# A change to a kernel

A Trainium2 kernel in raw Bass. Each change is traced through the code before it is run; then its result is given, and at the end why.

## The inputs

From the reference program:

~~~python
D_MODEL = 1024
BATCH = 1
SEQ = 512
DEPTH = 2
HEAD_DIM = 64
BLOCK = 128
EPS = 1e-6
FOX_HEADS = 4
MLA_HEADS = 4
MLA_Q_RANK = 256
MLA_KV_RANK = 128
MLA_NOPE_DIM = 64
MLA_ROPE_DIM = 32
MLA_V_DIM = 64
ROPE_THETA = 10000.0
SWA_HEADS = 4
SWA_KV_HEADS = 2
WINDOW = 128
DSA_HEADS = 4
DSA_IDX_HEADS = 8
DSA_IDX_DIM = 32
DSA_TOPK_MAX = 256
N_ALIBI = SWA_HEADS + DSA_HEADS
N_EXPERTS = 16
N_GROUPS = 4
EXPERTS_PER_GROUP = N_EXPERTS // N_GROUPS
TOP_K_EXPERTS = 2
D_EXPERT = 256
IN_SIZES = (
    FOX_HEADS * HEAD_DIM, FOX_HEADS * HEAD_DIM, FOX_HEADS * HEAD_DIM, FOX_HEADS,
    MLA_Q_RANK, MLA_KV_RANK, MLA_ROPE_DIM,
    SWA_HEADS * HEAD_DIM, SWA_KV_HEADS * HEAD_DIM, SWA_KV_HEADS * HEAD_DIM,
    DSA_HEADS * HEAD_DIM, HEAD_DIM, HEAD_DIM,
    DSA_IDX_HEADS * DSA_IDX_DIM, DSA_IDX_DIM, DSA_IDX_HEADS,
)
N_IN = sum(IN_SIZES)
D_MIX = FOX_HEADS * HEAD_DIM + MLA_HEADS * MLA_V_DIM + SWA_HEADS * HEAD_DIM + DSA_HEADS * HEAD_DIM
def setup_inputs(seed: int = 0) -> dict:
    key = jax.random.key(seed)
    ks = jax.random.split(key, 24)
    f32 = jnp.float32
    nrm = lambda k, shape, s: jax.random.normal(k, shape, f32) * s
    D = D_MODEL
    return {
        'x': nrm(ks[0], (BATCH, SEQ, D), 1.0),
        'c': nrm(ks[1], (BATCH, D), 1.0),
        'w_ada': nrm(ks[2], (DEPTH, D, 6 * D), 0.5 * D ** -0.5),
        'b_ada': nrm(ks[3], (DEPTH, 6 * D), 0.02),
        'g_norm1': 1.0 + nrm(ks[4], (DEPTH, D), 0.02),
        'w_in': nrm(ks[5], (DEPTH, D, N_IN), D ** -0.5),
        'b_forget': 1.0 + nrm(ks[6], (DEPTH, FOX_HEADS), 0.1),
        'g_q_mla': 1.0 + nrm(ks[7], (DEPTH, MLA_Q_RANK), 0.02),
        'w_q_up': nrm(ks[8], (DEPTH, MLA_Q_RANK, MLA_HEADS * (MLA_NOPE_DIM + MLA_ROPE_DIM)), MLA_Q_RANK ** -0.5),
        'g_kv_mla': 1.0 + nrm(ks[9], (DEPTH, MLA_KV_RANK), 0.02),
        'w_kv_up': nrm(ks[10], (DEPTH, MLA_KV_RANK, MLA_HEADS * (MLA_NOPE_DIM + MLA_V_DIM)), MLA_KV_RANK ** -0.5),
        'sinks': nrm(ks[11], (DEPTH, SWA_HEADS), 0.5),
        'w_out': nrm(ks[12], (DEPTH, D_MIX, D), D_MIX ** -0.5),
        'g_norm2': 1.0 + nrm(ks[13], (DEPTH, D), 0.02),
        'w_router': nrm(ks[14], (D, N_EXPERTS), D ** -0.5),
        'b_router': nrm(ks[15], (N_EXPERTS,), 0.01),
        'w_gate': nrm(ks[16], (DEPTH, N_EXPERTS, D, D_EXPERT), D ** -0.5),
        'w_up': nrm(ks[17], (DEPTH, N_EXPERTS, D, D_EXPERT), D ** -0.5),
        'w_down': nrm(ks[18], (DEPTH, N_EXPERTS, D_EXPERT, D), D_EXPERT ** -0.5),
        'g_final': 1.0 + nrm(ks[19], (D,), 0.02),
    }
def setup_inputs(seed=0):
    import zlib
    import numpy as np
    out = dict(_drawn_inputs(seed))
    spreads = {}
    factors = {'g_norm1': 2.819,
     'b_forget': 3.225,
     'g_q_mla': 8.0,
     'g_kv_mla': 4.598,
     'g_final': 8.053,
     'sinks': 8.0}
    for name, (base, spread) in spreads.items():
        noise = np.random.default_rng([zlib.crc32(name.encode()), seed]).standard_normal(out[name].shape)
        drawn = base * np.exp(spread * noise) if base else spread * noise
        out[name] = __import__('jax').numpy.asarray(drawn.astype(out[name].dtype))
    for name, factor in factors.items():
        out[name] = (out[name] * factor).astype(out[name].dtype)
    return out
~~~

## The kernel

This version passes the check below. Parts that the changes do not touch are left out, as marked.

~~~python
import concourse.bass as bass
from concourse import mybir
import numpy as np
F32 = mybir.dt.float32
I32 = mybir.dt.int32
ALU = mybir.AluOpType
ACT = mybir.ActivationFunctionType
AX = mybir.AxisListType
P = 128
SEQ, D, DEPTH = 512, 1024, 2
TT = SEQ // P
KT = D // P
HD = 64
HEADS = 4
# ... lines 15 to 17 left out
NOPE, ROPE = 64, 32
# ... lines 19 to 22 left out
SIZES = [256, 256, 256, 4, 256, 128, 32, 256, 128, 128, 256, 64, 64, 256, 32, 8]
NAMES = ["aq", "ak", "av", "af", "bcq", "bckv", "bkr", "cq", "ck", "cv", "dq", "dk", "dv", "dqi", "dki", "dwi"]
OFF = {n: int(sum(SIZES[:i])) for i, n in enumerate(NAMES)}
N_IN = sum(SIZES)
CHUNKS = [("dq", 384), ("dqi", 296), ("bcq", 384), ("aq", 384), ("ak2", 388), ("cq", 384), ("cv", 128)]
CHUNK_AT = [OFF["dq"], OFF["dqi"], OFF["bcq"], OFF["aq"], OFF["aq"] + 384, OFF["cq"], OFF["cv"]]
SLOTS, SLOT = 2, 8 * 388
ADA = 256
ADA_SLOT = KT * ADA
OWN, NEXT = 4 * D // ADA, 2 * D // ADA
MODS = OWN + NEXT
MAX_TILES = NE + 8
# ... lines 35 to 43 stand in the diff
    return 0, P * (i + 1)
def idx_jobs(i):
    return [(("idx", i, h), "act") for h in range(IDX_HEADS)]
def mod_jobs(*chunks):
    return [(("mod", j), "dve") for j in chunks]
def h2_jobs(i):
    return [(("h2", i, 0), "act"), (("h2", i, 1), "dve")]
# ... lines 51 to 70 stand in the diff
        jobs += [(("T", u), "act" if u % 2 else "dve")]
# ... lines 72 to 109 left out
        at = n if n < 4 else 6 + n - 4
        rows[0, at] = -8 * s * pos
        rows[1, at] = 8 * s
    for at in (4, 5, 10):
# ... lines 114 to 121 left out
def trunk(nc, x_in, c_in, w_ada, b_ada, g_norm1, w_in, b_forget, g_q_mla, w_q_up, g_kv_mla, w_kv_up, sinks,
# ... lines 123 to 129 left out
    tok = sb("tok", TT, D)
    qA, kA = sb("qA", 4, SEQ), sb("kA", 4, SEQ)
    qB, kB = sb("qB", 4, SEQ), sb("kB", 4, SEQ)
    qC, kC = sb("qC", 4, SEQ), sb("kC", 2, SEQ)
    qD, kD = sb("qD", 4, SEQ), sb("kD", SEQ)
    vA, vB, vC, vD = sb("vA", TT, 260), sb("vB", TT, 256), sb("vC", TT, 128), sb("vD", TT, 64)
# ... lines 136 to 138 left out
    wq_n, wq_r, wq_s = sb("wq_n", 2, 256), sb("wq_r", 2, 128), sb("wq_s", 2, 128)
    wk_n, wk_v = sb("wk_n", 256), sb("wk_v", 256)
# ... lines 141 to 143 left out
    gtB = sb("gtB", D)
    modT = sb("modT", 48)
    biasT = sb("biasT", 48)
    bada = sb("bada", P)
    ada_acc = sb("ada_acc", 2, ADA)
    vecT = sb("vecT", 20)
    scaleT = sb("scaleT", 16)
    small = sb("small", 256)
    cT = small[:, 0:8]
    cact = small[:, 8:16]
    ss = small[:, 16:20]
    rstd = small[:, 20:24]
    sinkb = small[:, 24:28]
    nsink = small[:, 28:32]
    brt = small[:, 32:48]
    bfg = small[:, 48:49]
    epsc = small[:, 49:50]
# ... lines 161 to 168 left out
    iota, before, token = route[:, 0:P], route[:, P:2 * P], route[:, 2 * P:2 * P + TT]
    ints = nc.alloc_sbuf_tensor("ints", [P, 128], I32)
# ... lines 171 to 176 left out
    next_i = ints[:, 76:76 + DEPTH]
    wr = sb("wr", KT, NE)
    wkr = sb("wkr", KT, 2 * ROPE)
# ... lines 180 to 210 left out
    sem = nc.alloc_semaphore
# ... lines 212 to 224 stand in the diff
    psum_filled, act_drained, dve_drained = sem("psum_filled"), sem("act_drained"), sem("dve_drained")
    dve_step, act_step = sem("dve_step"), sem("act_step")
    squares_ready, root_ready, xhat_ready = sem("squares_ready"), sem("root_ready"), sem("xhat_ready")
    relu_used, topk_done = sem("relu_used"), sem("topk_done")
    cq_squared, latents_ready, krope_ready = sem("cq_squared"), sem("latents_ready"), sem("krope_ready")
    qrope_ready, scales_ready = sem("qrope_ready"), sem("scales_ready")
# ... lines 231 to 235 left out
    rows2_ready, rows2_stored = sem("rows2_ready"), sem("rows2_stored")
# ... lines 237 to 241 left out
    gu_filled, silu_ready, hidden_ready = sem("gu_filled"), sem("silu_ready"), sem("hidden_ready")
    down_filled, y_taken = sem("down_filled"), sem("y_taken")
    y_stored = [sem(f"y_stored{n}") for n in range(2)]
    choice_landed = [sem(f"choice_landed{n}") for n in range(TT)]
    sp_passed, pool_passed, dve_passed, pe_passed = [sem(f"{e}_passed") for e in ("sp", "pool", "dve", "pe")]
    last_of_layer = sem("combined")
    combined = last_of_layer
    first_layer_sem, last_layer_sem = small_landed, last_of_layer
    jobs = plan()
# ... lines 251 to 259 left out
    def wait_filled(eng, name):
        eng.wait_ge(psum_filled, index[name] + 1)
    def wait_drained(eng, name):
        eng.wait_ge(act_drained if drainer[name] == "act" else dve_drained, ordinal[name])
# ... lines 264 to 266 left out
    def slot(n, cols):
        at = (n % SLOTS) * SLOT
        return wbuf[:, at:at + KT * cols].rearrange("p (k n) -> p k n", k=KT)
    def ada_slot(j):
        at = KT * D + (j % 2) * ADA_SLOT
        return wbuf[:, at:at + ADA_SLOT].rearrange("p (k n) -> p k n", k=KT)
    def first_slot(j):
        if j % 4 < 2:
            return ada_slot(j % 4)
        return (qB, kB)[j % 4 - 2][:, :, :].rearrange("p h n -> p (h n)").rearrange("p (k n) -> p k n", k=KT)
    def mod_col(j):
        return (2 * D // P + j * (ADA // P)) % 48
    wo = wbuf[:, 0:KT * D].rearrange("p (k n) -> p k n", k=KT)
# ... lines 280 to 284 left out
    chunk_last_job = ["kvD", "kiwi", "ckv", ("kA", 0), ("vA", 3), "kC", "vC"]
    last_unit = len(UNITS) - 1
# ... lines 287 to 294 stand in the diff
              squares_ready: 2 * TT, root_ready: 2 * TT, xhat_ready: TT, relu_used: 3 * IDX_HEADS, topk_done: 3,
              cq_squared: 3, latents_ready: 1, krope_ready: 2, qrope_ready: 1, scales_ready: 2, nsink_ready: 1,
# ... lines 297 to 300 left out
    for landed in choice_landed:
        totals[landed] = 32
    def pair_totals(pairs):
        return {gu_landed[0]: pairs * 32, gu_landed[1]: pairs * 32, d_landed[0]: pairs * 16, d_landed[1]: pairs * 16,
                idx_ready: pairs * 2, xg_landed[0]: pairs * 16, xg_landed[1]: pairs * 16, xt_filled: pairs * 4,
# ... lines 306 to 312 stand in the diff
        def _(pool):
            nc.gpsimd.memset(ones[:, :], 1.0).then_inc(consts_set, 1)
            nc.gpsimd.memset(epsc, EPS).then_inc(consts_set, 1)
# ... lines 316 to 364 left out
        def _(act):
            step = [0]
            def link(ins):
# ... lines 368 to 379 stand in the diff
                    last = nc.scalar.activation(dst, src, ACT.Copy)
                last.then_inc(act_drained, 1)
# ... lines 382 to 398 stand in the diff
                                         bias=modT[:, k:k + 1], scale=scaleT[:, k:k + 1]).then_inc(act_drained, 1)
                for m in range(2):
                    drain_pair(("qD", m), qD, m)
# ... lines 402 to 468 left out
                def modulate2(dst, src, k):
                    return nc.scalar.activation(dst, src, ACT.Identity, bias=modT[:, 24 + k:25 + k],
                                                scale=scaleT[:, 8 + k:9 + k])
                def h2_half(i):
                    wait_filled(act, ("h2", i, 0))
# ... lines 474 to 480 stand in the diff
                        .then_inc(act_drained, 1)
                spread("gt1")
                for i in range(TT):
# ... lines 484 to 490 stand in the diff
                spread("gt2")
# ... lines 492 to 495 left out
                with act.Fori(0, pairs) as pair:
# ... lines 497 to 500 left out
                        last.then_inc(xt_act, 1)
# ... lines 502 to 514 stand in the diff
            def link(ins):
# ... lines 516 to 525 stand in the diff
                return nc.vector.scalar_tensor_tensor(out=out, in0=slot[:, k, :], scalar=cact[:, k:k + 1], in1=out,
                                                      op0=ALU.mult, op1=ALU.add)
            def rank(dst, src, tmp):
                link(nc.vector.memset(dst, 0.0))
                G = src.shape[1]
                for j in range(4):
                    for lo, hi, op in ((0, j, ALU.is_gt), (j + 1, 4, ALU.is_ge)):
                        if lo < hi:
# ... lines 534 to 557 stand in the diff
                        dve.wait_ge(ada_landed[j % 2], 16 * (j // 2 + 1))
                    ins = ada_step(ada_acc[:, j % 2, :], ada_slot(j), k)
# ... lines 560 to 563 left out
                def mod_chunk(j):
                    for k in range(KT):
                        mod_step(j, k)
                def mod_drain(j):
                    at = mod_col(j)
# ... lines 569 to 584 stand in the diff
                wait_filled(dve, "kiwi")
# ... lines 586 to 588 left out
                wait_filled(dve, "wiT")
                nc.vector.tensor_scalar(wi, bank("wiT")[:, 0:32].rearrange("p (i h) -> p i h", i=TT),
                                        (IDX_HEADS * IDX_DIM) ** -0.5, None, ALU.mult).then_inc(dve_drained, 1)
                wait_drained(dve, "wiT")
                for i in range(1, TT):
                    at, w = P * (i * (i + 1) // 2 - 1), P * (i + 1)
                    sc = score[:, 0:w]
                    for h in range(IDX_HEADS):
# ... lines 597 to 608 left out
                        link(nc.vector.match_replace(sc, max8, sc, TAKEN))
# ... lines 610 to 623 stand in the diff
                nc.vector.tensor_scalar(fg[0], fg[1], -8.0, None, ALU.mult).then_inc(forget_ready, 1)
                dve.wait_ge(forget_ready, 1)
                nc.vector.tensor_scalar(fg[1], fg[1], 8.0, None, ALU.mult).then_inc(forget_ready, 1)
# ... lines 627 to 629 left out
                for m in range(2):
                    nc.vector.scalar_tensor_tensor(out=cqT[:, m, :], in0=cqT[:, m, :], scalar=vecT[:, 16 + m:17 + m],
# ... lines 632 to 637 stand in the diff
                wait_filled(dve, "qBs")
                nc.vector.tensor_tensor(rope2, bank("qBs")[:, :], sinT, ALU.mult).then_inc(dve_drained, 1)
                wait_drained(dve, "qBs")
                dve.wait_ge(krope_ready, 2)
                for h in range(HEADS):
                    s = slice(32 * h, 32 * h + 32)
# ... lines 644 to 651 stand in the diff
# ... lines 652 to 698 left out
                diagonals(0, modT[:, 16:24])
# ... lines 700 to 706 stand in the diff
# ... lines 707 to 711 left out
                for i in range(TT):
# ... lines 713 to 727 left out
                    if i > 0:
# ... lines 729 to 735 stand in the diff
                    if i == TT - 2:
                        diagonals(1, modT[:, 40:48])
                mod_drain(MODS - 2)
# ... lines 739 to 843 left out
                for i in range(TT):
                    dve.wait_ge(choice_landed[i], 32)
                    for c, y in enumerate((tok[:, i, :], hT[:, 2 * i:2 * i + 2, :].rearrange("p a n -> p (a n)"))):
# ... lines 847 to 862 stand in the diff
                return nc.tensor.matmul(dst, lhsT, rhs, start=first, stop=last)
# ... lines 864 to 880 left out
            nc.tensor.transpose(banks[7][:, 0:16], bada[0:16, :], ident[0:16, 0:16]).then_inc(first_turned, 1)
            pe.wait_ge(first_used, NEXT)
            for j in range(2 * NEXT):
# ... lines 884 to 889 stand in the diff
                    wait_bank(pe, ("mod", j))
# ... lines 891 to 908 stand in the diff
                wait_drained(pe, "kvD")
# ... lines 910 to 915 stand in the diff
# ... lines 916 to 919 left out
                pe.wait_ge(win_landed[2], 16)
                for m in range(2):
# ... lines 922 to 931 stand in the diff
                project(("kA", 0), 3, 256, P)
# ... lines 933 to 940 stand in the diff
                        last = mm(bank(("vA", i))[:, 0:260], hT[:, k, i * P:(i + 1) * P], slot(4, 388)[:, k, 128:388],
# ... lines 942 to 952 left out
                pe.wait_ge(win_landed[5], 16)
# ... lines 954 to 959 stand in the diff
                    for k in range(KT):
                        last = mm(bank("vC")[:, i * P:(i + 1) * P], hT[:, k, i * P:(i + 1) * P], slot(6, 128)[:, k, :],
# ... lines 962 to 968 stand in the diff
                features("qBs", P, lambda k: wq_s[:, k, :], cqT, 2)
# ... lines 970 to 972 left out
                for m in range(2):
                    wait_bank(pe, ("vB", m))
                    for j in range(2):
# ... lines 976 to 983 stand in the diff
# ... lines 984 to 1134 left out
                pe.sem_inc(layer_end, 1)
                pe.wait_ge(layer_go, l + 1)
        @block.sync
# ... lines 1138 to 1229 stand in the diff
                def store_rows(i):
                    sp.wait_ge(rows2_ready, i + 1)
                    sp.dma_start(norm_rows2[i * P:(i + 1) * P, :], tok[:, i, :]).then_inc(rows2_stored, 16)
# ... lines 1233 to 1254 left out
                with sp.Fori(1, pairs) as pair:
# ... lines 1256 to 1261 left out
                    for s in range(2):
                        sp.wait_ge(down_filled, pair * 4 + (2 * s + 2))
# ... lines 1264 to 1279 stand in the diff
            for i in range(TT):
                sp.wait_ge(fin_rows, i + 1)
                sp.dma_start(out.rearrange("b (i p) d -> p (b i) d", p=P)[:, i, :], tok[:, i, :]).then_inc(stored, 16)
# ... lines 1283 to 1299 left out
~~~

## The check

Each version is built for the chip and then run in the instruction-level simulator with its race detector on. The run must end, and the outputs must be finite and agree with the reference within bounds. A version can fail by a data race, a semaphore race, a deadlock, NaN or inf, wrong values, a read of memory that it has not written, or a refusal by the build. The simulator fills memory that was never written with NaN and refuses most reads of bytes that still belong to an earlier tile.

## Change 1, to the kernel above

~~~diff
--- before.py
+++ after.py
@@ -35,9 +35,10 @@
 OTHERS = MAX_TILES - NE
 GROUPS = "ABCD"
 UNITS = [(g, i, h) for g in GROUPS for i in range(TT) for h in range(HEADS)]
-STEPS = [(j, k) for j in range(6, OWN) for k in range(KT)]
+WITH_UNITS = 12
+STEPS = [(j, k) for j in range(WITH_UNITS, OWN) for k in range(KT)]
 STEP_AT = {u: STEPS[len(STEPS) * u // len(UNITS):len(STEPS) * (u + 1) // len(UNITS)] for u in range(len(UNITS))}
-MOD_AT = {next(u for u in range(len(UNITS)) if (j, KT - 1) in STEP_AT[u]) + 2: j for j in range(6, OWN - 1)}
+MOD_AT = {next(u for u in range(len(UNITS)) if (j, KT - 1) in STEP_AT[u]) + 2: j for j in range(WITH_UNITS, OWN - 1)}
 def keys(g, i):
     if g == "C":
         return (0, P) if i == 0 else ((i - 1) * P, 2 * P)
@@ -51,20 +52,21 @@
 def plan():
     jobs = [("bias", "act")]
     jobs += [(("h1", k), "act" if k % 2 else "dve") for k in range(KT)]
-    jobs += [(("qD", m), "act") for m in range(2)] + [("kvD", "act")]
+    jobs += [(("qD", m), "act") for m in range(2)] + [("kvD", "act")] + mod_jobs(0, 1)
     jobs += [(("qi", m), "dve") for m in range(2)] + [("kiwi", "dve"), ("vDT", "act"), ("wiT", "dve")]
+    jobs += mod_jobs(2, 3)
     jobs += idx_jobs(1)
     jobs += [(("cq", m), "act") for m in range(2)] + [("ckv", "act")]
     jobs += idx_jobs(2)
-    jobs += [("kr", "act")] + mod_jobs(0, 1)
+    jobs += [("kr", "act")] + mod_jobs(4, 5)
     jobs += [(("qA", m), "act") for m in range(2)] + [(("kA", 0), "act")]
     jobs += idx_jobs(3)
-    jobs += [(("kA", 1), "act")] + mod_jobs(2, 3)
+    jobs += [(("kA", 1), "act")] + mod_jobs(6, 7)
     jobs += [(("vA", i), "act") for i in range(TT)] + [("afT", "act"), ("ssq", "act"), ("ssk", "act")]
-    jobs += [(("qC", m), "act") for m in range(2)] + [("kC", "act"), ("vC", "act")]
+    jobs += [(("qC", m), "act") for m in range(2)] + [("kC", "act")] + mod_jobs(8, 9) + [("vC", "act")]
     jobs += [(("qBn", m), "act") for m in range(2)] + [("qBr", "dve"), ("qBs", "dve")]
     jobs += [(("kBn", m), "act") for m in range(2)] + [(("vB", m), "act") for m in range(2)]
-    jobs += mod_jobs(4, 5)
+    jobs += mod_jobs(10, 11)
     n = len(UNITS)
     jobs += [(("S", u), "dve") for u in range(3)]
     for u in range(n):
@@ -212,13 +214,14 @@
     consts_landed, consts_set = sem("consts_landed"), sem("consts_set")
     layer_passed = sem("layer_passed")
     layer_end, layer_go, stored = sem("layer_end"), sem("layer_go"), sem("stored")
-    c_ready, next_ready, first_bias_ready = sem("c_ready"), sem("next_ready"), sem("first_bias_ready")
+    c_landed, c_ready, next_ready, first_bias_ready = sem("c_landed"), sem("c_ready"), sem("next_ready"), sem("first_bias_ready")
     first_ada_landed, first_bada_landed = [sem(f"first_ada_landed{n}") for n in range(4)], sem("first_bada_landed")
+    first_small_landed = sem("first_small_landed")
     first_used, first_filled, first_turned, first_mod = sem("first_used"), sem("first_filled"), sem("first_turned"), sem("first_mod")
-    first_step = sem("first_step")
-    fin_squares, fin_root, fin_rstd, fin_rows = sem("fin_squares"), sem("fin_root"), sem("fin_rstd"), sem("fin_rows")
+    first_step, first_squares, first_root = sem("first_step"), sem("first_squares"), sem("first_root")
+    first_rows, first_scaled = sem("first_rows"), sem("first_scaled")
+    fin_rows = sem("fin_rows")
     small_landed, nsink_ready = sem("small_landed"), sem("nsink_ready")
-    bada_landed = sem("bada_landed")
     ada_landed, ada_used = [sem(f"ada_landed{n}") for n in range(2)], sem("ada_used")
     win_landed = [sem(f"win_landed{n}") for n in range(len(CHUNKS))]
     rope_landed, wout_landed = sem("rope_landed"), sem("wout_landed")
@@ -287,8 +290,8 @@
     def pairs_of(eng):
         eng.wait_ge(routed, 1)
         return eng.value_load(pairs_i[0:1, 0:1], min_val=NE // 2, max_val=MAX_TILES // 2)
-    CONSTS, SMALLS = 14, 19
-    totals = {small_landed: SMALLS * 16, ada_used: MODS, bada_landed: 32,
+    CONSTS, SMALLS = 13, 19 + 2 + SLOTS
+    totals = {small_landed: SMALLS * 16, ada_used: MODS,
               ada_landed[0]: MODS // 2 * 16, ada_landed[1]: MODS // 2 * 16,
               rope_landed: 32, wout_landed: 16,
               psum_filled: len(jobs), act_drained: count["act"], dve_drained: count["dve"],
@@ -306,7 +309,7 @@
                 xt_act: pairs * 2 + 2, xt_dve: pairs * 2 + 2, gu_filled: pairs * 2, silu_ready: pairs * 2,
                 hidden_ready: pairs * 2 + 2, down_filled: pairs * 4 + 4, y_taken: pairs * 4 + 8,
                 y_stored[0]: pairs * 16 + 16, y_stored[1]: pairs * 16 + 16}
-    for n, landed in enumerate(win_landed):
+    for landed in win_landed[SLOTS:]:
         totals[landed] = 16
     with nc.Block() as block:
         @block.gpsimd
@@ -368,12 +371,10 @@
                 step[0] += 1
                 ins.then_inc(act_step, 1)
                 act.wait_ge(act_step, step[0])
-            def norm_root(k, i):
-                nc.scalar.activation(tok[:, i, :], x[:, i, :], ACT.Square, accum_out=ss[:, i:i + 1])\
-                    .then_inc(squares_ready, 1)
-                act.wait_ge(squares_ready, TT * k + i + 1)
-                nc.scalar.activation(rstd[:, i:i + 1], ss[:, i:i + 1], ACT.Sqrt, bias=epsc, scale=1.0 / D)\
-                    .then_inc(root_ready, 1)
+            def norm_root(i, squares, roots, n):
+                nc.scalar.activation(tok[:, i, :], x[:, i, :], ACT.Square, accum_out=ss[:, i:i + 1]).then_inc(squares, 1)
+                act.wait_ge(squares, n)
+                nc.scalar.activation(rstd[:, i:i + 1], ss[:, i:i + 1], ACT.Sqrt, bias=epsc, scale=1.0 / D).then_inc(roots, 1)
             def drain(name, *moves):
                 wait_filled(act, name)
                 for dst, src in moves:
@@ -382,17 +383,18 @@
             def drain_pair(name, dst, m):
                 b = bank(name)
                 drain(name, (dst[0:64, 2 * m, :], b[0:64, :]), (dst[0:64, 2 * m + 1, :], b[64:128, :]))
+            act.wait_ge(c_landed, 16)
+            nc.scalar.activation(cact, cT, ACT.Silu).then_inc(c_ready, 1)
             act.wait_ge(consts_landed, CONSTS * 16)
             act.wait_ge(consts_set, 3)
-            nc.scalar.activation(cact, cT, ACT.Silu).then_inc(c_ready, 1)
+            for i in range(TT):
+                norm_root(i, first_squares, first_root, i + 1)
+            act.wait_ge(first_small_landed, SMALLS * 16)
+            act.wait_ge(first_scaled, 1)
             with act.Fori(0, DEPTH) as l:
-                for i in range(TT):
-                    norm_root(0, i)
                 drain("bias", (biasT[:, :], bank("bias")[:, 0:48]))
-                act.wait_ge(small_landed, SMALLS * 16)
                 nc.scalar.activation(nsink, sinkb, ACT.Copy, scale=-1.0).then_inc(nsink_ready, 1)
                 link(nc.scalar.activation(nbfg[0:4, :], bfg[0:4, :], ACT.Copy, scale=-1.0))
-                act.wait_ge(scales_ready, 1)
                 for k in range(1, KT, 2):
                     wait_filled(act, ("h1", k))
                     nc.scalar.activation(hT[:, k, :], bank(("h1", k))[:, :], ACT.Identity,
@@ -474,7 +476,7 @@
                     for k in range(4):
                         last = modulate2(hT[:, k, i * P:(i + 1) * P], bank(("h2", i, 0))[:, k * P:(k + 1) * P], k)
                     last.then_inc(act_drained, 1)
-                act.wait_ge(scales_ready, 2)
+                act.wait_ge(scales_ready, 1)
                 def router(i):
                     wait_filled(act, ("router", i))
                     nc.scalar.activation(rout[:, 0, i * NE:(i + 1) * NE], bank(("router", i))[:, 0:NE], ACT.Sigmoid)\
@@ -484,7 +486,7 @@
                     if i > 0:
                         h2_half(i - 1)
                     act.wait_ge(x_added, 2 * i + 2)
-                    norm_root(1, i)
+                    norm_root(i, squares_ready, root_ready, i + 1)
                     if 0 < i < TT - 1:
                         router(i - 1)
                 wait_drained(act, ("out", TT - 1, 1))
@@ -502,13 +504,12 @@
                     for s in range(2):
                         act.wait_ge(gu_filled, pair * 2 + (s + 1))
                         nc.scalar.activation(sg[s], banks[2 + s][:, 0:256], ACT.Silu).then_inc(silu_ready, 1)
+                for i in range(TT):
+                    act.wait_ge(combined, 2 * i + 2)
+                    norm_root(i, squares_ready, root_ready, TT + i + 1)
                 act.sem_inc(layer_end, 1)
                 act.wait_ge(layer_go, l + 1)
             totals[act_step] = step[0]
-            for i in range(TT):
-                nc.scalar.activation(tok[:, i, :], x[:, i, :], ACT.Square, accum_out=ss[:, i:i + 1]).then_inc(fin_squares, 1)
-            act.wait_ge(fin_squares, TT)
-            nc.scalar.activation(rstd, ss, ACT.Sqrt, bias=epsc, scale=1.0 / D).then_inc(fin_root, 1)
         @block.vector
         def _(dve):
             step = [0]
@@ -516,10 +517,18 @@
                 step[0] += 1
                 ins.then_inc(dve_step, 1)
                 dve.wait_ge(dve_step, step[0])
-            def norm_rows(k, i, ready):
-                dve.wait_ge(root_ready, TT * k + i + 1)
-                link(nc.vector.reciprocal(rstd[:, i:i + 1], rstd[:, i:i + 1]))
+            def norm_rows(i, roots, n, after, ready):
+                dve.wait_ge(roots, n)
+                after(nc.vector.reciprocal(rstd[:, i:i + 1], rstd[:, i:i + 1]))
                 nc.vector.tensor_scalar(tok[:, i, :], x[:, i, :], rstd[:, i:i + 1], None, ALU.mult).then_inc(ready, 1)
+            def first_link(ins):
+                first[0] += 1
+                ins.then_inc(first_step, 1)
+                dve.wait_ge(first_step, first[0])
+            first = [0]
+            def scale1(ready):
+                nc.vector.scalar_tensor_tensor(out=scaleT[:, 0:8], in0=modT[:, 8:16], scalar=1.0, in1=vecT[:, 0:8],
+                                               op0=ALU.add, op1=ALU.mult).then_inc(ready, 1)
             def ada_step(out, slot, k):
                 if k == 0:
                     return nc.vector.tensor_scalar(out, slot[:, 0, :], cact[:, 0:1], None, ALU.mult)
@@ -534,24 +543,28 @@
                             link(nc.vector.tensor_tensor(tmp[:, :, lo:hi], src[:, :, j:j + 1].to_broadcast([P, G, hi - lo]),
                                                          src[:, :, lo:hi], op))
                             link(nc.vector.tensor_tensor(dst[:, :, lo:hi], dst[:, :, lo:hi], tmp[:, :, lo:hi], ALU.add))
-            dve.wait_ge(consts_landed, CONSTS * 16)
-            nc.vector.tensor_scalar(next_i, iota[:, 0:DEPTH], 1.0, float(DEPTH - 1), ALU.add, ALU.min).then_inc(next_ready, 1)
             dve.wait_ge(c_ready, 1)
             for j in range(NEXT):
                 dve.wait_ge(first_ada_landed[j % 4], 16 * (j // 4 + 1))
                 for k in range(KT):
                     ins = ada_step(first_acc[:, j, :], first_slot(j), k)
                     if k < KT - 1:
-                        ins.then_inc(first_step, 1)
-                        dve.wait_ge(first_step, j * (KT - 1) + k + 1)
+                        first_link(ins)
                     else:
                         ins.then_inc(first_used, 1)
+                if j % 2:
+                    norm_rows(j // 2, first_root, j // 2 + 1, first_link, first_rows)
+            dve.wait_ge(consts_landed, CONSTS * 16)
+            nc.vector.tensor_scalar(next_i, iota[:, 0:DEPTH], 1.0, float(DEPTH - 1), ALU.add, ALU.min).then_inc(next_ready, 1)
             dve.wait_ge(first_turned, 1)
             nc.vector.tensor_copy(biasT[:, 0:16], banks[7][:, 0:16]).then_inc(first_bias_ready, 1)
             dve.wait_ge(first_bias_ready, 1)
             dve.wait_ge(first_filled, 1)
             nc.vector.tensor_tensor(modT[:, 0:16], banks[6][:, 0:16], biasT[:, 0:16], ALU.add).then_inc(first_mod, 1)
             dve.wait_ge(first_mod, 1)
+            dve.wait_ge(first_small_landed, SMALLS * 16)
+            scale1(first_scaled)
+            dve.wait_ge(first_scaled, 1)
             with dve.Fori(0, DEPTH) as l:
                 def mod_step(j, k):
                     if k == 0:
@@ -569,16 +582,17 @@
                     wait_filled(dve, ("mod", j))
                     nc.vector.tensor_tensor(modT[:, at:at + 2], bank(("mod", j))[:, 0:2], biasT[:, 2 * j:2 * j + 2], ALU.add)\
                         .then_inc(dve_drained, 1)
-                dve.wait_ge(small_landed, SMALLS * 16)
-                nc.vector.scalar_tensor_tensor(out=scaleT[:, 0:8], in0=modT[:, 8:16], scalar=1.0, in1=vecT[:, 0:8],
-                                               op0=ALU.add, op1=ALU.mult).then_inc(scales_ready, 1)
-                for i in range(TT):
-                    norm_rows(0, i, xhat_ready)
-                dve.wait_ge(scales_ready, 1)
                 for k in range(0, KT, 2):
                     wait_filled(dve, ("h1", k))
                     nc.vector.tensor_scalar(hT[:, k, :], bank(("h1", k))[:, :], scaleT[:, k:k + 1], modT[:, k:k + 1],
                                             ALU.mult, ALU.add).then_inc(dve_drained, 1)
+                mod_chunk(0)
+                mod_chunk(1)
+                wait_drained(dve, "bias")
+                mod_drain(0)
+                mod_chunk(2)
+                mod_drain(1)
+                mod_chunk(3)
                 for m in range(2):
                     wait_filled(dve, ("qi", m))
                     nc.vector.tensor_copy(qi[:, m, :], bank(("qi", m))[:, :]).then_inc(dve_drained, 1)
@@ -610,14 +624,9 @@
                     nc.vector.tensor_scalar(selmask[:, at:at + w], sc, TAKEN / 2, NEG, ALU.is_gt, ALU.mult)\
                         .then_inc(topk_done, 1)
                     dve.wait_ge(topk_done, i)
-                    if i == 1:
-                        wait_drained(dve, "bias")
-                    else:
-                        mod_drain(2 * i - 4)
-                    mod_chunk(2 * i - 2)
-                    if i > 1:
-                        mod_drain(2 * i - 3)
-                    mod_chunk(2 * i - 1)
+                    for j in (2 * i + 2, 2 * i + 3):
+                        mod_drain(j - 2)
+                        mod_chunk(j)
                 wait_drained(dve, "afT")
                 dve.wait_ge(softplus_ready, 1)
                 link(nc.vector.tensor_tensor_scan(fg[1], fg[2], fg[3], 0.0, ALU.add, ALU.add))
@@ -632,6 +641,9 @@
                                                    in1=rq, op0=ALU.mult, op1=ALU.mult)
                 nc.vector.scalar_tensor_tensor(out=ckvT, in0=ckvT, scalar=vecT[:, 18:19], in1=rk,
                                                op0=ALU.mult, op1=ALU.mult).then_inc(latents_ready, 1)
+                for j in (10, 11):
+                    mod_drain(j - 2)
+                    mod_chunk(j)
                 dve.wait_ge(rope_landed, 32)
                 wait_filled(dve, "qBr")
                 nc.vector.tensor_tensor(rope1, bank("qBr")[:, :], cosT, ALU.mult).then_inc(dve_drained, 1)
@@ -644,8 +656,8 @@
                     nc.vector.tensor_tensor(qB[64:96, h, :], rope1[s, :], rope2[s, :], ALU.add)
                     last = nc.vector.tensor_tensor(kB[64:96, h, :], krT[0:32, :], krS[0:32, :], ALU.add)
                 last.then_inc(qrope_ready, 1)
-                mod_drain(4)
-                mod_drain(5)
+                mod_drain(10)
+                mod_drain(11)
                 def scores(u):
                     g, i, h = UNITS[u]
                     n = keys(g, i)[1]
@@ -700,7 +712,7 @@
                 mod_drain(OWN - 1)
                 nc.vector.scalar_tensor_tensor(out=scaleT[:, 8:16], in0=modT[:, 32:40], scalar=1.0, in1=vecT[:, 8:16],
                                                op0=ALU.add, op1=ALU.mult).then_inc(scales_ready, 1)
-                dve.wait_ge(scales_ready, 2)
+                dve.wait_ge(scales_ready, 1)
                 mod_chunk(OWN)
                 def h2_half(i):
                     wait_filled(dve, ("h2", i, 1))
@@ -729,7 +741,7 @@
                         h2_half(i - 1)
                     if i < TT - 1:
                         mod_chunk(OWN + 2 * i + 1)
-                    norm_rows(1, i, rows2_ready)
+                    norm_rows(i, root_ready, i + 1, link, rows2_ready)
                     if i < TT - 1:
                         mod_drain(OWN + 2 * i)
                         mod_chunk(OWN + 2 * i + 2)
@@ -847,16 +859,19 @@
                         nc.vector.scalar_tensor_tensor(out=x[:, i, :], in0=y, scalar=gates[:, c * TT + i:c * TT + i + 1],
                                                        in1=x[:, i, :], op0=ALU.mult, op1=ALU.add).then_inc(combined, 1)
                         dve.wait_ge(combined, 2 * i + c + 1)
+                    if i > 0:
+                        norm_rows(i - 1, root_ready, TT + i, link, xhat_ready)
+                norm_rows(TT - 1, root_ready, 2 * TT, link, xhat_ready)
+                dve.wait_ge(small_landed, SMALLS * 16)
+                scale1(scales_ready)
+                dve.wait_ge(scales_ready, 2)
+                dve.wait_ge(xhat_ready, TT)
                 dve.sem_inc(layer_end, 1)
                 dve.wait_ge(layer_go, l + 1)
             totals[dve_step] = step[0]
-            dve.wait_ge(fin_root, 1)
             dve.wait_ge(consts_landed, (CONSTS + 1) * 16)
-            nc.vector.reciprocal(rstd, rstd).then_inc(fin_rstd, 1)
-            dve.wait_ge(fin_rstd, 1)
             for i in range(TT):
-                nc.vector.scalar_tensor_tensor(out=tok[:, i, :], in0=x[:, i, :], scalar=rstd[:, i:i + 1], in1=gtB[:, :],
-                                               op0=ALU.mult, op1=ALU.mult).then_inc(fin_rows, 1)
+                nc.vector.tensor_tensor(tok[:, i, :], tok[:, i, :], gtB[:, :], ALU.mult).then_inc(fin_rows, 1)
         @block.tensor
         def _(pe):
             def mm(dst, lhsT, rhs, first=True, last=True):
@@ -884,6 +899,8 @@
                 last = mm(banks[6][:, j:j + 1], first_acc[:, j // 2, (j % 2) * P:(j % 2 + 1) * P], ones[:, 0:1])
             last.then_inc(first_filled, 1)
             pe.wait_ge(first_mod, 1)
+            pe.wait_ge(first_rows, TT)
+            pe.wait_ge(first_small_landed, SMALLS * 16)
             with pe.Fori(0, DEPTH) as l:
                 def mod_sum(j):
                     pe.wait_ge(ada_used, j + 1)
@@ -891,18 +908,16 @@
                     for n in range(2):
                         last = mm(bank(("mod", j))[:, n:n + 1], ada_acc[:, j % 2, n * P:(n + 1) * P], ones[:, 0:1])
                     last.then_inc(psum_filled, 1)
-                pe.wait_ge(bada_landed, 32)
                 turn("bias", [(bank("bias")[:, 0:48], bada[0:48, :], 48)])
-                pe.wait_ge(xhat_ready, TT)
                 for k in range(KT):
                     turn_rows(("h1", k), k)
                 wait_drained(pe, ("h1", KT - 1))
                 wait_drained(pe, ("h1", KT - 2))
-                pe.wait_ge(win_landed[0], 16)
                 for m in range(2):
                     project(("qD", m), 0, m * P, P)
                 project("kvD", 0, 256, P)
-                pe.wait_ge(win_landed[1], 16)
+                mod_sum(0)
+                mod_sum(1)
                 for m in range(2):
                     project(("qi", m), 1, m * P, P)
                 project("kiwi", 1, 256, 40)
@@ -910,6 +925,8 @@
                 turn("vDT", [(bank("vDT")[:, i * 64:(i + 1) * 64], vdT[0:64, i * P:(i + 1) * P], 64) for i in range(TT)])
                 wait_drained(pe, "kiwi")
                 turn("wiT", [(bank("wiT")[:, i * 8:(i + 1) * 8], kiwiT[0:8, i * P:(i + 1) * P], 8) for i in range(TT)])
+                mod_sum(2)
+                mod_sum(3)
                 def index_scores(i):
                     for h in range(IDX_HEADS):
                         name, r = ("idx", i, h), slice(32 * (h % 4), 32 * (h % 4) + 32)
@@ -922,10 +939,9 @@
                     project(("cq", m), 2, m * P, P)
                 project("ckv", 2, 256, P)
                 index_scores(2)
-                pe.wait_ge(small_landed, SMALLS * 16)
                 features("kr", 2 * ROPE, lambda k: wkr[:, k, :], hT, KT)
-                mod_sum(0)
-                mod_sum(1)
+                mod_sum(4)
+                mod_sum(5)
                 pe.wait_ge(win_landed[3], 16)
                 for m in range(2):
                     project(("qA", m), 3, m * P, P)
@@ -933,8 +949,8 @@
                 index_scores(3)
                 pe.wait_ge(win_landed[4], 16)
                 project(("kA", 1), 4, 0, P)
-                mod_sum(2)
-                mod_sum(3)
+                mod_sum(6)
+                mod_sum(7)
                 for i in range(TT):
                     wait_bank(pe, ("vA", i))
                     for k in range(KT):
@@ -954,6 +970,8 @@
                 for m in range(2):
                     project(("qC", m), 5, m * P, P)
                 project("kC", 5, 256, P)
+                mod_sum(8)
+                mod_sum(9)
                 pe.wait_ge(win_landed[6], 16)
                 wait_bank(pe, "vC")
                 for i in range(TT):
@@ -962,7 +980,6 @@
                                   k == 0, k == KT - 1)
                 last.then_inc(psum_filled, 1)
                 pe.wait_ge(latents_ready, 1)
-                pe.wait_ge(small_landed, SMALLS * 16)
                 for m in range(2):
                     features(("qBn", m), P, lambda k: wq_n[:, k, m * P:(m + 1) * P], cqT, 2)
                 features("qBr", P, lambda k: wq_r[:, k, :], cqT, 2)
@@ -976,8 +993,8 @@
                         i = 2 * m + j
                         last = mm(bank(("vB", m))[:, j * 256:(j + 1) * 256], ckvT[:, i * P:(i + 1) * P], wk_v[:, :])
                     last.then_inc(psum_filled, 1)
-                mod_sum(4)
-                mod_sum(5)
+                mod_sum(10)
+                mod_sum(11)
                 Q = {"A": qA, "B": qB, "C": qC, "D": qD}
                 K = {"A": lambda h: kA[:, h, :], "B": lambda h: kB[:, h, :], "C": lambda h: kC[:, h // 2, :],
                      "D": lambda h: kD[:, :]}
@@ -1138,92 +1155,104 @@
         def _(sp):
             def flat_bias(l, first, last):
                 return b_ada[bass.ds(l, 1)].rearrange("a (r n) -> (a r) n", n=P)[first:last, :]
+            def layer(l, t):
+                return t[bass.ds(l, 1)]
+            def flat(l, t, pattern, **kw):
+                return layer(l, t).rearrange(pattern, **kw)
+            def load_columns(l, n, landed):
+                cols = CHUNKS[n][1]
+                sp.dma_start(slot(n, cols), flat(l, w_in, "a (k p) n -> p (a k) n", p=P)[:, :, CHUNK_AT[n]:CHUNK_AT[n] + cols])\
+                    .then_inc(landed, 16)
+            def load_small(l, after, landed):
+                sp.dma_start(bada[0:32, :], flat_bias(l, 2 * D // P, 48)).then_inc(landed, 16)
+                sp.dma_start(bada[32:48, :], flat_bias(after, 0, 16)).then_inc(landed, 16)
+                wi_d = flat(l, w_in, "a (k p) n -> p (a k) n", p=P)
+                for dst, src in [(vecT[:, 0:8], flat(l, g_norm1, "a (k p) -> p (a k)", p=P)),
+                                 (vecT[:, 8:16], flat(l, g_norm2, "a (k p) -> p (a k)", p=P)),
+                                 (vecT[:, 16:18], flat(l, g_q_mla, "a (k p) -> p (a k)", p=P)),
+                                 (vecT[:, 18:19], flat(l, g_kv_mla, "a (k p) -> p (a k)", p=P)),
+                                 (bfg[0:4, :], flat(l, b_forget, "a h -> h a")),
+                                 (sinkb, layer(l, sinks).partition_broadcast(P))]:
+                    sp.dma_start(dst, src, allow_slow_non_contiguous=True).then_inc(landed, 16)
+                wq = flat(l, w_q_up, "a (k p) (h e) -> p (a k) h e", p=P, h=HEADS)
+                for k in range(2):
+                    sp.dma_start(wq_n[:, k, :].rearrange("p (h e) -> p h e", h=HEADS),
+                                 wq[:, k, :, 0:NOPE]).then_inc(landed, 16)
+                    sp.dma_start(wq_r[:, k, :].rearrange("p (h e) -> p h e", h=HEADS),
+                                 wq[:, k, :, NOPE:]).then_inc(landed, 16)
+                    for a in range(2):
+                        sp.dma_start(wq_s[:, k, :].rearrange("p (h b e) -> p h b e", h=HEADS, b=2)[:, :, a, :],
+                                     wq[:, k, :, NOPE + 16 * (1 - a):NOPE + 16 * (2 - a)],
+                                     allow_slow_non_contiguous=True).then_inc(landed, 16)
+                wkv = flat(l, w_kv_up, "a p (h b e) -> p (a h) b e", h=HEADS, b=2)
+                sp.dma_start(wk_n[:, :].rearrange("p (h e) -> p h e", h=HEADS), wkv[:, :, 0, :]).then_inc(landed, 16)
+                sp.dma_start(wk_v[:, :].rearrange("p (h e) -> p h e", h=HEADS), wkv[:, :, 1, :]).then_inc(landed, 16)
+                for at, frm, n in ((0, 0, ROPE), (ROPE, ROPE // 2, ROPE // 2), (ROPE * 3 // 2, 0, ROPE // 2)):
+                    sp.dma_start(wkr[:, :, at:at + n], wi_d[:, :, OFF["bkr"] + frm:OFF["bkr"] + frm + n],
+                                 allow_slow_non_contiguous=True).then_inc(landed, 16)
+            sp.dma_start(cT, c_in.rearrange("b (k p) -> p (b k)", p=P), allow_slow_non_contiguous=True).then_inc(c_landed, 16)
+            def load_first_ada(j):
+                wa0 = w_ada[0:1].rearrange("a (k p) n -> p (a k) n", p=P)
+                sp.dma_start(first_slot(j), wa0[:, :, j * ADA:(j + 1) * ADA]).then_inc(first_ada_landed[j % 4], 16)
+            load_first_ada(0)
+            load_first_ada(1)
             for dst, src in [(x[:, :, :], x_in.rearrange("b (i p) d -> p (b i) d", p=P)),
                              (ident[:, :], k_ident), (route[:, :], k_route), (causal[:, :], k_causal), (window[:, :], k_window),
                              (qC[64:66, :, :], k_rows[:, 0:4, :]), (kC[64:66, :, :], k_rows[:, 4:6, :]),
                              (qD[64:66, :, :], k_rows[:, 6:10, :]), (kD[64:66, :], k_rows[:, 10, :]),
                              (qA[65:66, :, :], k_rows[0:1, 11:15, :]), (kA[64:65, :, :], k_rows[0:1, 15:19, :]),
                              (wr[:, :, :], w_router.rearrange("(k p) e -> p k e", p=P)),
-                             (brt, b_router.rearrange("(a e) -> a e", a=1).partition_broadcast(P)),
-                             (cT, c_in.rearrange("b (k p) -> p (b k)", p=P))]:
+                             (brt, b_router.rearrange("(a e) -> a e", a=1).partition_broadcast(P))]:
                 sp.dma_start(dst, src, allow_slow_non_contiguous=True).then_inc(consts_landed, 16)
             sp.dma_start(bada[0:16, :], flat_bias(0, 0, 16)).then_inc(first_bada_landed, 16)
-            wa0 = w_ada[0:1].rearrange("a (k p) n -> p (a k) n", p=P)
-            for j in range(NEXT):
+            for j in range(2, NEXT):
                 if j >= 4:
                     sp.wait_ge(first_used, j - 3)
-                sp.dma_start(first_slot(j), wa0[:, :, j * ADA:(j + 1) * ADA]).then_inc(first_ada_landed[j % 4], 16)
+                load_first_ada(j)
+            sp.wait_ge(first_turned, 1)
+            load_small(0, min(1, DEPTH - 1), first_small_landed)
+            for n in range(SLOTS):
+                load_columns(0, n, first_small_landed)
+            sp.wait_ge(first_used, NEXT)
             sp.wait_ge(next_ready, 1)
             with sp.Fori(0, DEPTH) as l:
-                def layer(t):
-                    return t[bass.ds(l, 1)]
-                def flat(t, pattern, **kw):
-                    return layer(t).rearrange(pattern, **kw)
                 after = sp.value_load(next_i[0:1, bass.ds(l, 1)], min_val=0, max_val=DEPTH - 1)
-                wi_d = flat(w_in, "a (k p) n -> p (a k) n", p=P)
                 def load_in(n):
-                    cols = CHUNKS[n][1]
-                    if n >= SLOTS:
-                        wait_filled(sp, chunk_last_job[n - SLOTS])
-                    sp.dma_start(slot(n, cols), wi_d[:, :, CHUNK_AT[n]:CHUNK_AT[n] + cols]).then_inc(win_landed[n], 16)
+                    wait_filled(sp, chunk_last_job[n - SLOTS])
+                    load_columns(l, n, win_landed[n])
                 def load_ada(j):
                     if j >= 2:
                         sp.wait_ge(ada_used, j - 1)
                     whose, at = (l, 2 * D + j * ADA) if j < OWN else (after, (j - OWN) * ADA)
                     sp.dma_start(ada_slot(j), w_ada[bass.ds(whose, 1)].rearrange("a (k p) n -> p (a k) n", p=P)[:, :, at:at + ADA])\
                         .then_inc(ada_landed[j % 2], 16)
-                sp.wait_ge(first_used, NEXT)
-                sp.wait_ge(first_turned, 1)
-                load_in(0)
-                sp.dma_start(bada[0:32, :], flat_bias(l, 2 * D // P, 48)).then_inc(bada_landed, 16)
-                sp.dma_start(bada[32:48, :], flat_bias(after, 0, 16)).then_inc(bada_landed, 16)
-                for dst, src in [(vecT[:, 0:8], flat(g_norm1, "a (k p) -> p (a k)", p=P)),
-                                 (vecT[:, 8:16], flat(g_norm2, "a (k p) -> p (a k)", p=P)),
-                                 (vecT[:, 16:18], flat(g_q_mla, "a (k p) -> p (a k)", p=P)),
-                                 (vecT[:, 18:19], flat(g_kv_mla, "a (k p) -> p (a k)", p=P)),
-                                 (bfg[0:4, :], flat(b_forget, "a h -> h a")),
-                                 (sinkb, layer(sinks).partition_broadcast(P))]:
-                    sp.dma_start(dst, src, allow_slow_non_contiguous=True).then_inc(small_landed, 16)
-                wq = flat(w_q_up, "a (k p) (h e) -> p (a k) h e", p=P, h=HEADS)
-                for k in range(2):
-                    sp.dma_start(wq_n[:, k, :].rearrange("p (h e) -> p h e", h=HEADS),
-                                 wq[:, k, :, 0:NOPE]).then_inc(small_landed, 16)
-                    sp.dma_start(wq_r[:, k, :].rearrange("p (h e) -> p h e", h=HEADS),
-                                 wq[:, k, :, NOPE:]).then_inc(small_landed, 16)
-                    for a in range(2):
-                        sp.dma_start(wq_s[:, k, :].rearrange("p (h b e) -> p h b e", h=HEADS, b=2)[:, :, a, :],
-                                     wq[:, k, :, NOPE + 16 * (1 - a):NOPE + 16 * (2 - a)],
-                                     allow_slow_non_contiguous=True).then_inc(small_landed, 16)
-                wkv = flat(w_kv_up, "a p (h b e) -> p (a h) b e", h=HEADS, b=2)
-                sp.dma_start(wk_n[:, :].rearrange("p (h e) -> p h e", h=HEADS), wkv[:, :, 0, :]).then_inc(small_landed, 16)
-                sp.dma_start(wk_v[:, :].rearrange("p (h e) -> p h e", h=HEADS), wkv[:, :, 1, :]).then_inc(small_landed, 16)
-                for at, frm, n in ((0, 0, ROPE), (ROPE, ROPE // 2, ROPE // 2), (ROPE * 3 // 2, 0, ROPE // 2)):
-                    sp.dma_start(wkr[:, :, at:at + n], wi_d[:, :, OFF["bkr"] + frm:OFF["bkr"] + frm + n],
-                                 allow_slow_non_contiguous=True).then_inc(small_landed, 16)
-                load_in(1)
                 load_ada(0)
                 load_ada(1)
+                load_ada(2)
+                load_ada(3)
                 load_in(2)
                 load_in(3)
-                load_ada(2)
-                load_ada(3)
-                load_in(4)
-                load_in(5)
                 load_ada(4)
                 load_ada(5)
+                load_ada(6)
+                load_in(4)
+                load_ada(7)
+                load_in(5)
                 sp.wait_ge(relu_used, 3 * IDX_HEADS)
                 sp.dma_start(cosT, k_cos).then_inc(rope_landed, 16)
                 sp.dma_start(sinT, k_sin).then_inc(rope_landed, 16)
+                load_ada(8)
+                load_ada(9)
                 load_in(6)
-                load_ada(6)
-                load_ada(7)
+                load_ada(10)
+                load_ada(11)
                 sp.wait_ge(forget_ready, 2)
                 for h in range(HEADS):
                     sp.dma_start(qA[64:65, h, :], fg[0][h:h + 1, :]).then_inc(forget_landed, 16)
                     sp.dma_start(kA[65:66, h, :], fg[1][h:h + 1, :]).then_inc(forget_landed, 16)
                 wait_filled(sp, "vC")
-                sp.dma_start(wo, flat(w_out, "a (k p) n -> p (a k) n", p=P)).then_inc(wout_landed, 16)
-                for j in range(8, MODS):
+                sp.dma_start(wo, flat(l, w_out, "a (k p) n -> p (a k) n", p=P)).then_inc(wout_landed, 16)
+                for j in range(12, MODS):
                     load_ada(j)
                 for n in range(OTHERS):
                     sp.dma_start(y_rows[(NE + n) * P:(NE + n + 1) * P, :], k_zero).then_inc(y_cleared, 16)
@@ -1264,16 +1293,24 @@
                         sp.sem_inc(sp_passed, 1)
                         load_d(experts[s], s)
                         store(pair * 2 + (s - 2), s)
+                second = sp.value_load(next_i[0:1, bass.ds(after, 1)], min_val=0, max_val=DEPTH - 1)
+                load_small(after, second, small_landed)
+                sp.wait_ge(gu_filled, pairs * 2)
+                sp.sem_inc(sp_passed, 1)
+                load_columns(after, 0, small_landed)
+                sp.wait_ge(down_filled, pairs * 4 + 4)
+                sp.sem_inc(sp_passed, 1)
+                load_columns(after, 1, small_landed)
                 for s in range(2):
                     store(pairs * 2 + (s - 2), s)
-                sp.wait_ge(layer_end, (l + 1) * 4)
-                sp.sem_inc(layer_passed, 1)
                 for counter, last in pair_totals(pairs).items():
                     sp.wait_ge(counter, last)
                     sp.sem_inc(sp_passed, 1)
                 sp.sem_inc(sp_passed, 1)
                 for counter, last in totals.items():
                     sp.wait_ge(counter, last)
+                sp.wait_ge(layer_end, (l + 1) * 4)
+                sp.sem_inc(layer_passed, 1)
                 sp.sem_clear(range(first_layer_sem.num, last_layer_sem.num + 1))
                 sp.sem_inc(layer_go, 1)
             sp.dma_start(gtB[:, :], g_final.rearrange("(a n) -> a n", a=1).partition_broadcast(P)).then_inc(consts_landed, 16)
~~~

### Trace

1. The diff, in order.
- `WITH_UNITS = 12`: STEPS and STEP_AT cover j = 12..15, MOD_AT j = 12..14.
- `plan()`: mod 0,1 after kvD; 2,3 after wiT; 4,5 after kr; 6,7 after kA1; 8,9 after kC; 10,11 after vB.
- Semaphores: adds c_landed, first_small_landed, first_squares, first_root, first_rows, first_scaled; drops bada_landed and most fin_*.
- CONSTS 13, SMALLS 23; win_landed totals only from index 2.
- ACT: Silu on c_landed; norms of x before the loop, and after `combined` in each layer.
- DVE: first norms among the first ada chunks; scale1 before the loop and at layer end; mod chunks and drains moved; final rows are tok times gtB.
- PE: waits on first_rows and first_small_landed before the loop; mod_sums moved.
- SP: helpers, early load_small and columns 0,1, new load_ada order, prefetch for the next layer, layer_end wait moved behind the totals.

2. Counts. The consts list has x, four tables, six row loads, wr, brt = 13. load_small has 2 bada, 6 vectors, 2*(1+1+2)=8 for wq, 2 for wkv, 3 for wkr = 21; two column loads make 23, which is SMALLS. Every wait on these semaphores asks for the full count, so mixed DMA completions cannot meet it early.

3. Prologue. Does an early column load hit live bytes? SLOT = 3104, so slots 0 and 1 cover wbuf 0..6207; the first ada slots start at KT*D = 8192. bada is overwritten only after `sp.wait_ge(first_turned, 1)`. DVE runs norm_rows at j = 1,3,5,7 for i = 0..3; each waits first_root i+1, and ACT computes that from x after consts_landed 208, whose DMAs SP issues before its first first_used wait. No cycle there. first_link counts 7 per chunk plus 1 per norm, through one counter.

4. Could first_acc, whose allocation is left out, lie under the early loads? In the passing code SP loaded slot 0 and the small weights after first_used and first_turned only, without first_filled, while PE could still read first_acc. Those bytes must already be disjoint. tok was likewise written by ACT with no wait on first_acc.

5. Layer tail. ACT writes tok[:, i, :] after `combined` 2i+2, both reads of row i being finished. root_ready runs to 4 in norm 2 and to 8 at the tail; norm_rows(i-1) waits TT+i, and the last waits 8. scales_ready goes 1, then 2. modT 8:16 holds the next layer's values, since mod_col(20) = 56 % 48 = 8. Totals for squares_ready, root_ready and xhat_ready are 8, 8 and 4. small_landed is awaited in full before the clear, and the next layer starts on layer_go. These agree.

6. Prefetch. Column 0 waits gu_filled pairs*2, column 1 waits down_filled pairs*4+4. The expert layout in wbuf is left out, so its overlap cannot be settled. The last down needs only stores issued in the SP loop, so waiting before the last stores closes no cycle visible here.

7. SP against DVE. load_ada(2),(3) need ada_used 1,2, from chunks 0,1 right after h1. load_in(2),(3) need kvD and kiwi. load_ada(4),(5) need chunks 2,3. load_ada(6) needs ada_used 5, from chunk 4, which DVE runs after topk of i = 1. So that topk must complete without anything SP issues later; it needs only idx(1,h).

8. Can idx(1,h) complete? PE order: wiT, `mod_sum(2)`, `mod_sum(3)`, then eight index scores. With mod 2 at job p, mod 3 is p+1 and idx(1,0) is p+2, so idx(1,5) is p+7, idx(1,6) is p+8 and idx(1,7) is p+9. The plan is one list in PE order; `bank(name)` and `wait_bank` serve every job. The lines that define them (251 to 266) are partly left out. PSUM has 8 banks per partition, and a list walked round those eight gives idx(1,6) the bank of mod 2, and idx(1,7) that of mod 3. The Trainium skill's PSUM page gives the eight banks; the rotation itself is read from the shape of the plan.

9. Who frees mod 2? DVE order after mod_chunk(3): qi, kiwi, wiT drains, then `for i in range(1, TT)`. At i = 1 it takes h = 0..7, runs max8/match_replace, increments topk_done, and only then runs `for j in (2 * i + 2, 2 * i + 3): mod_drain(j - 2)`, which is mod_drain(2), mod_drain(3). No earlier printed line drains mod 2.

10. The cycle. PE at idx(1,6) waits for mod 2's drain. DVE at h = 6 needs ACT's relu of idx(1,6), which needs PE's fill. mod_drain(2) stands behind that DVE work. Each stream is in program order, so no other schedule escapes it. Fewer than eight rotating banks would only bring the stop to an earlier h.

11. Does the same distance bite elsewhere? mod 4: then mod 5, qA0, qA1, kA0, idx(3,0), so p+8 is idx(3,3); mod 4 is drained at the end of i = 2, before idx 3 is consumed, so this is safe. mod 6: p+8 is ssk, drained at the end of i = 3, needing nothing past idx 3. mod 0,1 are drained before any qi drain. The old plan put mod 0,1 after kr and 2,3 after kA1, the same safe places; it had no DVE-drained mod pair directly before idx_jobs(1). The pair 2,3 is the only one parked across eight index scores that its own drain waits behind.

12. Remaining places. mod 8: mod 9, vC, qBn0,1, qBr, qBs, kBn0, kBn1 at p+8; drained right after latents_ready, fine. Units: 32 steps over 64 units, one per odd u; MOD_AT = {17:12, 33:13, 49:14}, distinct, and j = 15 ends at u = 63 before mod_drain(15). DVE ordinals follow job order throughout: mod2,3, mod4,5, mod6,7, mod8,9, qBr, qBs, mod10,11.

13. Weighing. Counts, prologue and tail close; the expert overlap is unseen. The one cycle is certain if banks rotate over eight, in the first layer, well before any output. The forecast is a deadlock between PE at idx(1,6) and DVE's undrained mod 2; the doubt is the hidden bank map.

Verdict before the run: it deadlocks (chance of passing: 17 in 100).

### Result

The version deadlocked.

~~~text
DeadlockException: Deadlock detected!
simulate(): machine quiescent with 25 timeline(s) still parked — deadlock:
  Core 0: ACT waits for PE, PE waits for DVE, DVE waits for ACT.
  The program has branches, so an instruction said to be still to come may never run.
  Core 0: ACT is stuck at I-237 (EventSemaphore, just before kernel.py:414): psum_filled (Sem140) is 25 and must be >= 26. PE I-2329 (Matmult, kernel.py:889) adds 1 on each pass of its loop, and PE is stuck in that loop at I-2458; 253 more instructions would add to it.
  Core 0: PE is stuck at I-2458 (Matmult, kernel
~~~

## Trying a fix

Step 10 found this cycle, one place off. `psum_filled` 25, awaited as 26, leaves ACT at idx(1,4), job 25. mod 2 is job 19, so the banks likely repeat after six jobs. Draining mod 2 and 3 before the index loop frees both; only that drain's position is at fault.

~~~diff
--- before.py
+++ after.py
@@ -605,4 +605,6 @@
                                         (IDX_HEADS * IDX_DIM) ** -0.5, None, ALU.mult).then_inc(dve_drained, 1)
                 wait_drained(dve, "wiT")
+                mod_drain(2)
+                mod_drain(3)
                 for i in range(1, TT):
                     at, w = P * (i * (i + 1) // 2 - 1), P * (i + 1)
@@ -626,5 +628,6 @@
                     dve.wait_ge(topk_done, i)
                     for j in (2 * i + 2, 2 * i + 3):
-                        mod_drain(j - 2)
+                        if i > 1:
+                            mod_drain(j - 2)
                         mod_chunk(j)
                 wait_drained(dve, "afT")
~~~

PE fills mod 2 and 3 right after wiT, and chunks 2 and 3 precede the qi drains, so the moved drains wait on nothing later. Job order and drain counts stay. At distance six, mod 4 to 9 are drained before their banks recur behind dependent work. The main risk is a race the deadlock hid, above all the next layer's column loads over unseen expert slots. Chance of passing: 66 in 100.

The patched version passed the check.

The run confirms that moving the two drains ends the deadlock; the patched version was not run on a chip. The patch cures the fault and gives up no part of the change, since PE fills mod 2 and 3 before the index scores anyway. "one place off" is false: idx(1,4) is two jobs before the trace's idx(1,6). The repeat after six jobs is a guess at the left-out bank map.

## Why change 1 failed

The deciding rule comes from the code: each engine runs its stream in order, and the drain stands behind work that needs the fill it blocks.

The kernel before the change had no mod drain at i = 1, only the wait for `bias` in its place, and it placed mod 0 and 1 after kr, so no mod drain stood behind index scores that needed its bank.

The semaphore waits are real ones, so a chip would hang too; unsatisfiable waits are a cause named by the Trainium skill's page on debugging hangs.

The trace in hindsight. The forecast was right. Steps 8 to 10 decided it: mod 2's drain stands behind the index scores of i = 1.

Step 8 is false in "idx(1,6) the bank of mod 2": the message's 26 is idx(1,4), six jobs after mod 2. Its "idx(1,7) that of mod 3" falls with it: at six jobs, mod 3's bank goes to idx(1,5). Steps 10 ("PE at idx(1,6)", "DVE at h = 6") and 13 ("PE at idx(1,6)") repeat it. The eight-bank rotation was a guess over left-out lines, though step 10 allowed for an earlier stop. The distance of eight in step 11, and in step 12 for mod 8, rested on it too. At six, mod 4's bank falls to idx(3,1), mod 6's to afT and mod 8's to qBs, and their drains still stand behind nothing that needs those fills.

The patched version settles, for the simulator, the unseen expert overlap of step 6 and the inferred placement of `first_acc` in step 4. No second fault showed.

To carry over. When jobs are inserted into a shared PSUM bank rotation, find the later job that reuses each new job's bank, and check that the new job's drain does not stand, in its engine's program order, behind work that needs that later fill.
